# A change to a kernel

A Trainium2 kernel in raw Bass. Each change is traced through the code before it is run; then its result is given, and at the end why.

## The inputs

From the reference program:

~~~python
D_MODEL = 1024
BATCH = 1
SEQ = 512
DEPTH = 1
HEAD_DIM = 128
N_HEADS = D_MODEL // HEAD_DIM
GDN_HEADS = N_HEADS // 2
NSA_HEADS = N_HEADS - GDN_HEADS
GDN_WIDTH = GDN_HEADS * HEAD_DIM
NSA_WIDTH = NSA_HEADS * HEAD_DIM
GDN_CONV = 4
GDN_CHUNK = 64
CMP_BLOCK = 32
CMP_STRIDE = 16
SEL_BLOCK = 64
N_SELECT = 16
WINDOW = 512
Q_BLOCK = 128
D_FF = 2816
FFN_CONV = 3
N_GATES = 3
IN_SPLITS = (GDN_WIDTH, GDN_WIDTH, GDN_WIDTH, GDN_WIDTH, GDN_HEADS, GDN_HEADS,
             NSA_WIDTH, HEAD_DIM, HEAD_DIM, HEAD_DIM, HEAD_DIM, HEAD_DIM, HEAD_DIM,
             N_GATES * NSA_HEADS)
N_IN = 4 * GDN_WIDTH + 2 * GDN_HEADS + NSA_WIDTH + 6 * HEAD_DIM + N_GATES * NSA_HEADS
EPS = 1e-6
NEG_INF = -1e30
FORCE_BONUS = 1e4
CHUNK = 64
N_META = 16
META_PAD = (CHUNK - N_META % CHUNK) % CHUNK
RMS_EPS = 1e-6
GLA_HEADS = 4
GLA_DK = D_MODEL // 8
GLA_DV = D_MODEL // 4
GLA_GATE_RANK = 16
GLA_GATE_NORM = 16.0
GLA_QK = GLA_HEADS * GLA_DK
GLA_VW = GLA_HEADS * GLA_DV
def setup_inputs(seed=0):
    out = dict(first_inputs(seed))
    for name, value in second_inputs(seed + 1).items():
        if name != "x":
            out[name + "_2"] = value
    return out
def setup_inputs(seed=0):
    import zlib
    import numpy as np
    out = dict(_drawn_inputs(seed))
    spreads = {}
    factors = {'norm1_w': 4.274,
     'gdn_out_norm_w': 5.154,
     'nsa_q_norm_w': 8.0,
     'nsa_k_norm_cmp': 29.367,
     'nsa_k_norm_slc': 8.0,
     'nsa_k_norm_win': 8.0,
     'cmp_k_pos': 8.0,
     'cmp_v_pos': 61.259,
     'norm2_w': 3.692,
     'ffn_conv_b': 3.82,
     'gla_b_gate_2': 2.83,
     'gla_norm_w_2': 98.561,
     'ssd_d_2': 200.0,
     'ssd_norm_w_2': 182.304,
     'ln_final_w_2': 22.825,
     'ln_mix_w_2': 3.583,
     'ssd_conv_b_2': 32.753,
     'ln_ffn_w_2': 64.0}
    for name, (base, spread) in spreads.items():
        noise = np.random.default_rng([zlib.crc32(name.encode()), seed]).standard_normal(out[name].shape)
        drawn = base * np.exp(spread * noise) if base else spread * noise
        out[name] = __import__('jax').numpy.asarray(drawn.astype(out[name].dtype))
    for name, factor in factors.items():
        out[name] = (out[name] * factor).astype(out[name].dtype)
    return out
~~~

## The kernel

This version passes the check below. Parts that the changes do not touch are left out, as marked.

~~~python
import concourse.bass as bass
from concourse import mybir
from contextlib import ExitStack
F32 = mybir.dt.float32
R32 = mybir.dt.float32r
U32 = mybir.dt.uint32
ALU = mybir.AluOpType
ACT = mybir.ActivationFunctionType
AX = mybir.AxisListType
M, A_, S_ = ALU.mult, ALU.add, ALU.subtract
NEG = -1e30
EPS = 1e-6
class Mark:
    def __init__(self, name, sem, base):
        self.name, self.sem, self.base = name, sem, base
# ... lines 16 to 18 left out
    def wait_ge(self, mark, v):
        v += mark.base
        if v > self.met.get(mark.sem.name, 0):
            self.e.wait_ge(mark.sem, v)
            self.met[mark.sem.name] = v
    def then_inc(self, ins, mark):
        ins.then_inc(mark.sem, 1)
        self.sent[mark.name] = self.sent.get(mark.name, 0) + 1
        self.end = (mark, self.sent[mark.name])
    def settle(self):
        self.wait_ge(*self.end)
CHAINS = [
# ... lines 31 to 39 stand in the diff
    [("at_pv", 16), ("go_mm2", 8), ("ss_mm", 32)],
    [("g3_mm", 26), ("gsq_mm", 4), ("cb_mm", 4)],
    [("gall", 4), ("sg_mm", 16)],
    [("scv", 1), ("st_sq", 40)],
# ... lines 44 to 50 stand in the diff
    [("u_sr", 5), ("g1_sc", 6), ("go_hi", 4), ("gk_x", 4), ("pj_t", 16)],
    [("w1a", 10), ("g0_ex", 1), ("g2_sc", 6), ("go_c", 8), ("pj_tM", 4)],
# ... lines 53 to 66 stand in the diff
    [("dc_v", 3), ("g1_dv", 20), ("gk_c", 4), ("xd", 16)],
    [("g0_rd", 1), ("g2_dv", 20), ("gkd", 4), ("yi", 16)],
    [("g1_rd", 1), ("g3_dv", 20), ("gS0", 4), ("yp", 16)],
    [("g2_rd", 1), ("g3_rd", 1), ("gat", 4), ("yv", 16)],
# ... lines 71 to 87 left out
def weave(*gens):
    gens = [[g, n, 0.0] for g, n in gens]
    while gens:
        for x in list(gens):
            x[2] += x[1]
            while x[2] >= 1:
                x[2] -= 1
                if next(x[0], 0) == 0:
                    gens.remove(x)
                    break
                yield
def together(*gens):
    for _ in weave(*gens):
# ... lines 101 to 108 left out
def ts(e, out, a, s1, op0, s2=None, op1=None):
    if op1 is None:
        return e.tensor_scalar(out, a, s1, None, op0)
    return e.tensor_scalar(out, a, s1, s2, op0, op1)
def stt(e, out, a, x, b, op0, op1):
    return e.scalar_tensor_tensor(out=out, in0=a, scalar=x, in1=b, op0=op0, op1=op1)
def bc(ap, n):
    a = ap.unsqueeze(2)
    return a.to_broadcast([a.shape[0], a.shape[1], n])
def rep(ap, n):
    a = ap.unsqueeze(1)
    return a.to_broadcast([a.shape[0], n, a.shape[2]])
# ... lines 121 to 124 left out
CONST = {}
GT = 64
ND = 512 - GT
# ... lines 128 to 164 left out
def _plan():
# ... lines 166 to 185 left out
    want("ada", 9, 10, 2048, False)
    want("win1", 11, 12, 2048)
    want("ada", 10, 12, 2048, False)
    want("win1t", 0, 1, 2048)
    want("ada", 12, 24, 2048, False)
# ... lines 191 to 212 left out
def _build(nc, D, ctx):
    s = Sems(nc, ctx)
    def sb(name, shape, dt=F32, c=ctx):
        return c.enter_context(nc.sbuf_tensor(name, shape, dt))
    cst = sb("cst", [128, D["consts"].shape[1]])
    C = {k: cst[:, o:o + n] for k, (o, n) in CONST.items()}
# ... lines 219 to 236 left out
    bank = [ctx.enter_context(nc.psum_tensor(f"bank{i}", [128, 512], F32)) for i in range(8)]
    ident = C["ident"]
    pm = bank[7]
    xd_ = nc.dram_tensor("x_spill", (128, 8, 512), F32).ap()
    gs_ = nc.dram_tensor("gate_spill", (128, 4, 512), F32).ap()
    yd_ = nc.dram_tensor("y_spill", (128, 8, 512), F32).ap()
    gg_ = nc.dram_tensor("gla_gates", (128, 16, 512), F32).ap()
# ... lines 244 to 250 stand in the diff
                sb(f"nr_{i}", [128, 4], F32, c))
    nb = {}
    with ExitStack() as ar:
# ... lines 254 to 256 left out
    with ExitStack() as ar:
# ... lines 258 to 278 left out
        with ExitStack() as a2:
# ... lines 280 to 283 left out
            PC = sb("PC", [32, 128], F32, a2)
# ... lines 285 to 293 left out
    with ExitStack() as ar:
        x1 = sb("x1", [128, 8, 512], F32, ar)
        nb[1] = norm_bufs(1, ar)
        nb[2] = nb[1]
# ... lines 298 to 303 stand in the diff
        with ExitStack() as am:
            vt = sb("vt", [128, 4, 1024], F32, am)
            Sg = sb("Sg", [128, 8, 256], F32, am)
# ... lines 307 to 309 left out
            msk = sb("msk", [128, 1024], U32, am)
# ... lines 311 to 320 left out
        with ExitStack() as a2:
            oh = sb("oh", [128, 8, 512], R32, a2)
            ol = sb("ol", [128, 8, 512], R32, a2)
# ... lines 324 to 374 left out
    gsel = sb("gsel", [128, 2, 128], U32)
    with ExitStack() as ar:
        s_ = sb("s_", [128, 16, 128], F32, ar)
        sr = sb("sr", [128, 256], F32, ar)
        top = sb("top", [128, 16, 16], F32, ar)
        tix = sb("tix", [128, 16, 16], U32, ar)
        best = sb("best", [128, 8, 16], F32, ar)
        pix = sb("pix", [128, 8, 16], U32, ar)
        pa = sb("pa", [128, 8, 16], U32, ar)
        paf = sb("paf", [128, 2, 128], F32, ar)
        sel = sb("sel", [128, 3, 128], F32, ar)
        ijw = sb("ijw", [128, 3, 128], F32, ar)
# ... lines 387 to 400 stand in the diff
        x3 = sb("x3", [128, 8, 512], F32, ar)
        sb("past_stage0", [128, 512], F32, ar)
        hT = sb("hT", [128, 1024], F32, ar)
# ... lines 404 to 408 left out
        fin = sb("fin", [128, 8, 512], F32, ar)
        nb[4] = norm_bufs(4, ar)
    plan = _plan()
    SLOT = {(n, i): k for k, (n, i, _, _) in enumerate(plan)}
    PART = {}
    for k, e in enumerate(plan):
# ... lines 415 to 461 left out
    def end_sc(a):
        a.then_inc(a.e.activation(dots[:, 0:1], C["ones"][:, 0:1], ACT.Copy), s("sc_end"))
    def end_ve(v):
        v.then_inc(v.e.memset(dots[:, 1:2], 0.0), s("ve_end"))
    def arrive(line, k):
        line.wait_ge(s("sc_end"), k)
        line.wait_ge(s("ve_end"), k)
    def mm(p, out, pairs, start=True, stop=True, check=True):
        for i, (l, r) in enumerate(pairs):
            ins = p.e.matmul(out, l, r, start=start and i == 0, stop=stop and i == len(pairs) - 1,
                             skip_group_check=not check)
        return ins
    def mm3(p, out, pairs, start=True, stop=True, check=True):
# ... lines 475 to 492 left out
    def dense(p, name, n0, n1, per, kt, rhs, ready, place, free, sem, v0, s0=0):
# ... lines 494 to 556 left out
    def norm_table(a):
        a.then_inc(a.e.activation(dots[:, 0:1], C["ones"][:, 0:1], ACT.Sqrt), s("sc"))
# ... lines 559 to 570 left out
    def norm_roots(a, i, src):
# ... lines 572 to 576 left out
        a.then_inc(a.e.activation(dots[:, 0:1], C["ones"][:, 0:1], ACT.Sqrt), s("sc"))
# ... lines 578 to 588 left out
    def norm_mean(v, i):
        nr = nb[i][2]
        v.wait_ge(s("st_mm"), 8 + i)
        v.then_inc(ts(v.e, nr[:, :], sum_bank(i)[:, 0:4], 1.0 / 1024, M, EPS, A_), s("ve"))
        v.settle()
        v.then_inc(v.e.reciprocal(nr[:, :], nr[:, :]), s("st_rc"))
    def norm_ve(v, i, src, wcol, shift=None, out=None):
# ... lines 596 to 605 left out
        for k in range(8):
            if out is not None:
                v.then_inc(stt(v.e, out[:, k, :], src[:, k, :], wcol[:, k:k + 1], bank[6][:, :], M, M), s("fin"))
# ... lines 609 to 611 left out
            v.then_inc(stt(v.e, nq[k % 3][:, :], src[:, k, :], wcol[:, k:k + 1], bank[6][:, :], M, M), s("nq"))
# ... lines 613 to 620 left out
    def ada_ve(v, i, k0, k1):
        v.wait_ge(s("scv"), 1)
        v.wait_ge(s(f"ring{SLOT['ada', i] % 4}"), 16 * (SLOT["ada", i] // 4 + 1))
        if i >= 19 and k0 == 0:
            v.wait_ge(s("ada"), ada_at[i - 3])
# ... lines 626 to 634 left out
    def ada_pe(p, i):
# ... lines 636 to 639 left out
        p.then_inc(ins, s("ada"))
# ... lines 641 to 671 left out
    def first_ve(v):
# ... lines 673 to 678 left out
        v.wait_ge(s("ada"), 6)
# ... lines 680 to 683 left out
        v.then_inc(stt(v.e, scl[:, 0:8], modc[:, 8:16], 1.0, cc["norm1"], A_, M), s("mods"))
# ... lines 685 to 737 left out
    def units_mean(v, x):
# ... lines 739 to 742 left out
        v.then_inc(ts(v.e, ur[r, c], bank[7][r, c], f, M, EPS, A_), s("ve"))
        v.settle()
        v.then_inc(v.e.reciprocal(ur[r, c], ur[r, c]), s("u_rc"))
    def units_scale(v, x):
        for j in range(*UNITS[x]):
            src, _, fac = unit[j]
            v.wait_ge(s("u_all"), j + 1)
            v.then_inc(stt(v.e, src, src, fac, bank[4 + j % 3][:, 0:src.shape[1]], M, M), s("u_fin"))
    cmp_in = lambda w: w[:, :].rearrange("p (a n) -> p a n", a=16)
    def compress_pe(p, c, half):
# ... lines 753 to 756 left out
        p.then_inc(mm(p, bank[3][:, 0:31], [(w[:, a, :], blk[:, 16 * half + a, :]) for a in range(16)],
                      half == 0, half == 1), s("cmp_h"))
        gone("cmpw1", 2 * c + half, s("cmp_h"), 2 * c + half + 1)
    def compressed_pe(p):
# ... lines 761 to 763 left out
        p.then_inc(mm(p, bank[3][:, 0:31], [(w2[:, 0:128], hidk[:, 0:31])], check=False), s("cmp2"))
        p.then_inc(mm(p, bank[3][0:31, 128:256], [(hid[:, 0:31], w2[:, 128:256])], check=False), s("cmp2"))
# ... lines 766 to 769 left out
    def blocks_ve(v, c):
# ... lines 771 to 775 left out
        v.then_inc(v.e.tensor_tensor(blk[:, 0:16, :], src[:, :, 0:31], bc(pos[:, 0:16], 31), A_), s("ve"))
        v.then_inc(v.e.tensor_tensor(blk[:, 16:32, :], src[:, :, 1:32], bc(pos[:, 16:32], 31), A_), s("blk"))
# ... lines 778 to 781 left out
    def decay_pe(p):
# ... lines 783 to 785 left out
        p.then_inc(mm(p, bank[3][:, 0:16], [(C["upper"], g16)], check=False), s("dc_mm"))
        p.then_inc(mm(p, bank[3][:, 16:32], [(C["ones"], g16)], check=False), s("dc_mm"))
# ... lines 788 to 1076 left out
    def lane_sc(a, j):
# ... lines 1078 to 1085 left out
        for i, what in enumerate(LANE):
# ... lines 1087 to 1102 left out
            elif what == "X0":
                a.then_inc(a.e.activation(t["X"], ps, ACT.Copy), sc)
# ... lines 1105 to 1108 left out
    def lane_ve(v, j):
        t, dv = chunk(j), s(f"g{j}_dv")
        ps = quad(bank[j][:, :])
        tt = v.e.tensor_tensor
        AT, XT, Y, X = t["AT"][:, :, :], t["XT"][:, :, :], t["Y"][:, :, :], t["X"]
        for _ in range(j):
            yield
        for i, what in enumerate(LANE):
# ... lines 1117 to 1122 left out
            if what == "beta":
                v.then_inc(tt(AT, ps, Y, M), dv)
                v.then_inc(tt(Y, Y, rep(C["upper"], 4), M), s("ve"))
# ... lines 1126 to 1128 left out
            elif what == "qk":
# ... lines 1130 to 1132 left out
                v.then_inc(tt(XT, AT, rep(C["lvl0"], 4), M), s("ve"))
                v.settle()
                v.then_inc(tt(XT, rep(ident, 4), XT, S_), s(f"g{j}_rd"))
            elif what[0] == "Y":
                v.then_inc(tt(Y, ps, rep(C["lvl" + what[1]], 4), M), dv)
            elif what[0:2] == "XT":
                v.then_inc(tt(XT, XT, ps, S_), dv)
            else:
                v.then_inc(tt(X, X, ps, S_), dv)
# ... lines 1142 to 1185 left out
        ins = a.e.activation(wh[q % 2][:, c], ring[k % 4][:, c], ACT.Copy)
# ... lines 1187 to 1192 left out
        ins = v.e.tensor_tensor(wl[q % 2][:, c], ring[k % 4][:, c], wh[q % 2][:, c].bitcast(F32), S_)
# ... lines 1194 to 1213 left out
    def chain_ve(v):
        tt = v.e.tensor_tensor
        for n, step in enumerate(CHAIN):
# ... lines 1217 to 1219 left out
            for mt in range(4):
# ... lines 1221 to 1236 left out
                if n == at:
                    r = gor[:, mt, :]
                    v.wait_ge(s("go_mm"), mt + 1)
                    v.then_inc(ts(v.e, r, bank[3][:, 0:4], 1 / 128, M, EPS, A_), s("ve"))
                    v.settle()
                    v.then_inc(v.e.reciprocal(r, r), s("go_rc"))
                if n == CHAIN_AT["all", mt]:
                    v.wait_ge(s("go_all"), mt + 1)
                    v.wait_ge(s("gzl"), 16)
                    v.then_inc(stt(v.e, t["out"], t["out"], cc["gdnn"], quad(bank[3][:, :]), M, M), s("ve"))
# ... lines 1247 to 1268 left out
    def attn_pe(p):
        for n in range(51):
# ... lines 1271 to 1295 left out
            if n >= 5 and n % 3 == 2:
# ... lines 1297 to 1304 left out
                pairs = [(vcmp[0:31, :], PC[0:31, 0:128])]
                pairs += [(tm[:, j, 128 * b:128 * b + 128], PT[b][:, 128 * j:128 * j + 128])
                          for b in range(2) for j in range(mt + 1)]
                p.then_inc(mm(p, pm[:, 128:256], pairs, check=False), s("at_pv"))
# ... lines 1309 to 1339 left out
    def attn_ve(v):
# ... lines 1341 to 1345 left out
        for n in range(51):
            if n < 48:
                ps, s4 = bank[4 + n % 2], st[:, n % 8, :]
                v.wait_ge(s("at_s"), n + 1)
                v.then_inc(v.e.tensor_reduce(s4[:, 0:1], ps[:, 0:span_of(n)], AX.X, ALU.max), s("ve"))
                v.settle()
                v.then_inc(ts(v.e, s4[:, 1:2], s4[:, 0:1], -1e25, ALU.max, -SCL, M), s("at_mx"))
            if 1 <= n < 49:
# ... lines 1354 to 1357 left out
                v.then_inc(ts(v.e, s4[:, 3:4], s4[:, 2:3], 1e-30, ALU.max, gates[:, mt, 3 * h + br:3 * h + br + 1], M),
# ... lines 1359 to 1383 left out
    def mixer_ve(v):
# ... lines 1385 to 1388 left out
        v.wait_ge(s("ada"), ada_at[23])
        v.then_inc(v.e.tensor_tensor(modc[:, 16:48], pm[:, 16:48], cc["adab"][:, 16:48], A_), s("ve"))
        v.settle()
        v.then_inc(stt(v.e, scl[:, 8:16], modc[:, 32:40], 1.0, cc["norm2"], A_, M), s("ve"))
# ... lines 1393 to 1465 left out
    def res_ve(v, z, n, gate, sem):
        v.wait_ge(s("ff"), z + 1)
        v.then_inc(stt(v.e, x1[:, n, :], bank[z % 6][:, :], modc[:, gate + n:gate + n + 1], x1[:, n, :], M, A_), sem)
    def ffn_ve(v):
        arrive(v, 3)
# ... lines 1471 to 1479 left out
        for half in range(2):
            for n in range(22):
# ... lines 1482 to 1486 left out
                v.then_inc(ts(v.e, c[:, :], ps[:, :], w[:, 2:3], M, w[:, 3:4], A_), s("ve"))
                v.settle()
                v.then_inc(stt(v.e, c[:, 1:512], ps[:, 0:511], w[:, 1:2], c[:, 1:512], M, A_), s("ve"))
                v.settle()
                v.then_inc(stt(v.e, c[:, 2:512], ps[:, 0:510], w[:, 0:1], c[:, 2:512], M, A_), s("fc"))
# ... lines 1492 to 1499 left out
            for n in range(8):
                res_ve(v, 8 + 30 * half + 22 + n, n, 40, s("rd"))
                if half:
                    norm_add(v, 2, n - 1)
                if half and n == 7:
# ... lines 1505 to 1510 stand in the diff
        for i in range(4):
            w = tiles(take(p, "qk2", i), 2, 8)
            for y in range(2):
# ... lines 1514 to 1535 left out
        def decays():
            p.wait_ge(s("g2w"), 16)
            for h in range(4):
                p.wait_ge(*((s("glo"), 2) if h < 2 else (s("G"), h - 1)))
                p.then_inc(mm(p, bank[4 + h % 2][:, :], [(g2w[:, 128 * h:128 * h + 128], glo[:, 16:528])]), s("G_mm"))
            for h in range(4):
                ins = mm(p, bank[7][:, 256 + 16 * h:272 + 16 * h], [(g2w[:, 128 * h:128 * h + 128], glo[:, 0:16])],
                         check=False)
            p.then_inc(ins, s("G_mm"))
        for i in range(4):
# ... lines 1546 to 1560 left out
            p.then_inc(mm3(p, bank[6 + i % 2][:, 0:256], [(mk(k), w(k)) for k in range(8)]), s("vm_mm"))
            gone("v2", i, s("vm_mm"), i + 1)
    def gla_in_sc(a):
        arrive(a, 4)
# ... lines 1565 to 1586 left out
    def gla_in_ve(v):
# ... lines 1588 to 1594 left out
                v.then_inc(v.e.tensor_copy(km[:, n - 4, :], ps[:, 0:16]), s("ve"))
# ... lines 1596 to 1605 left out
        for h in range(4):
            v.wait_ge(s("G_mm"), h + 1)
            v.then_inc(ts(v.e, G[:, h, :], bank[4 + h % 2][:, :], cc["bgate"][:, h:h + 1], A_), s("G"))
        v.wait_ge(s("G_mm"), 5)
# ... lines 1610 to 1613 left out
        for i in range(4):
            v.wait_ge(s("vm_mm"), i + 1)
# ... lines 1616 to 1637 left out
    def logs_ve(v):
        parts = ((lt, flat(G[:, :, :])), (ltm, flat(Gm[:, :, :])))
        v.wait_ge(s("gln"), 2)
        for l, z in parts:
            v.then_inc(stt(v.e, l, z, 0.0, l, ALU.min, S_), s("ve"))
        v.settle()
        for l, z in parts:
            v.then_inc(ts(v.e, l, l, 1 / 16, M), s("ve"))
        v.settle()
        for h in range(4):
            v.then_inc(v.e.tensor_tensor_scan(G[:, h, :], C["notfirst"], lt[:, 512 * h:512 * h + 512], 0.0, M, A_),
# ... lines 1649 to 1654 left out
    def gprep_sc(a, h):
        a.wait_ge(s("gcum"), 1)
        if h:
            a.wait_ge(s("gkd_mm"), h)
# ... lines 1659 to 1668 left out
    def gprep_ve(v, h):
        tt = v.e.tensor_tensor
# ... lines 1671 to 1681 left out
        v.then_inc(tt(kn, kh, eN, M), s("gkn"))
        v.then_inc(v.e.tensor_copy(glg[h % 2][:, :].unsqueeze(2), by8(eG)[:, :, 63:64]), s("ve"))
        v.settle()
        v.then_inc(tt(by8(eN), Gh3[:, :, 63:64].to_broadcast([128, 8, 64]), Gh3, S_), s("ge_d"))
        if h:
            v.wait_ge(s("gk_t"), h)
        v.then_inc(ts(v.e, kdm[:, :], Gm[:, h, :], Gm[:, h, 15:16], S_, -1.0, M), s("gk_d"))
# ... lines 1689 to 1697 left out
    def gscan_pe(p):
# ... lines 1699 to 1718 left out
        for h in range(5):
# ... lines 1720 to 1730 left out
            if here:
# ... lines 1732 to 1736 left out
                p.then_inc(ins, s("gkd_mm"))
                p.wait_ge(s("gk_c"), h + 1)
                p.then_inc(mm(p, bank[1][:, 0:256], [(kdmt[:, :], vm[:, 256 * h:256 * h + 256])]), s("gS0_mm"))
# ... lines 1740 to 1745 left out
            if here:
                qe = E[f"qe{h % 2}"]
                p.wait_ge(s("gkn"), h + 1)
# ... lines 1749 to 1818 left out
    def gscan_ve(v):
        def scan(h, c2):
            v.wait_ge(s("gS_mm"), 4 * h + c2 + 1)
            for c in range(2 * c2, min(2 * c2 + 2, 7)):
                v.settle()
                v.then_inc(stt(v.e, Sg[:, c + 1, :], Sg[:, c, :], glg[h % 2][:, c:c + 1],
                               bank[c2 % 2][:, 256 * (c % 2):256 * (c % 2) + 256], M, A_), s("gS"))
        v.wait_ge(s("msk"), 16)
        for h in range(5):
# ... lines 1828 to 1832 left out
            if here:
                v.wait_ge(s("gkd_mm"), h + 1)
                v.then_inc(ts(v.e, kdt[:, 0, :], bank[2][:, :], C["col01"][:, 0:1], M), s("ve"))
                v.then_inc(ts(v.e, kdt[:, 1, :], bank[2][:, :], C["col01"][:, 1:2], M), s("gkd"))
# ... lines 1837 to 1857 left out
            if h:
# ... lines 1859 to 1861 left out
                v.then_inc(ts(v.e, glr[:, :], bank[5][:, 0:4], 1 / 256, M, EPS, A_), s("ve"))
# ... lines 1863 to 1884 left out
        for k in range(9):
# ... lines 1886 to 1890 left out
            if k:
                v.wait_ge(s("oh"), k)
                v.then_inc(v.e.tensor_tensor(ol[:, k - 1, :], oT[:, k - 1, :], oh[:, k - 1, :].bitcast(F32), S_), s("ol"))
# ... lines 1894 to 2129 left out
        tt = v.e.tensor_tensor
# ... lines 2131 to 2158 left out
    def decays_ve(v, T):
        tt = v.e.tensor_tensor
        x = dtx.rearrange("p (a b) -> p a b", a=5)
        a2 = al2.rearrange("p (a b) -> p a b", a=4)
        if T == 1:
# ... lines 2164 to 2167 left out
            v.then_inc(tt(dtt[:, 0:4, :], bank[4][:, 0:128].rearrange("p (a b) -> p a b", a=4), rep(cc["dtb2"], 4), A_),
                       s("ve"))
            v.then_inc(tt(dtt[0:16, 4, :], bank[4][0:16, 128:160], cc["dtb2"][0:16, :], A_), s("dt_v"))
        if T == 4:
            v.wait_ge(s("dt_x"), 2)
            v.then_inc(stt(v.e, dtt[:, :, :], dtt[:, :, :], 0.0, x, ALU.max, A_), s("ve"))
            v.then_inc(ts(v.e, eac[:, 1, :], eac[:, 0, :], -1.0, M), s("ve"))
            v.settle()
            v.then_inc(tt(av[:, 0:4, :], dtt[:, 0:4, :], rep(eac[:, 1, :], 4), M), s("ve"))
            v.then_inc(tt(av[0:16, 4, :], dtt[0:16, 4, :], eac[0:16, 1, :], M), s("ve"))
            v.settle()
            v.then_inc(ts(v.e, a2[:, :, 0:32], av[:, 0:4, :], C["col01"][:, 0:1], M), s("ve"))
            v.then_inc(ts(v.e, a2[:, :, 32:64], av[:, 0:4, :], C["col01"][:, 1:2], M), s("dt_av"))
        if T == 7:
            v.wait_ge(s("dt_c"), 2)
            v.then_inc(v.e.tensor_copy(flat(ac[:, :, :]), bank[3][:, 0:160]), s("ve"))
            v.settle()
            v.then_inc(ts(v.e, nac[:, :, :], ac[:, 0:4, :], -1.0, M), s("ve"))
            v.then_inc(tt(dtx, bank[3][:, 160:320], flat(ac[:, :, :]), S_), s("dt_v"))
        if T == 10:
# ... lines 2188 to 2191 left out
            v.then_inc(ts(v.e, t8[:, :, 0, :], x[:, 0:4, :], C["col01"][:, 0:1], M), s("ve"))
            v.then_inc(ts(v.e, t8[:, :, 1, :], x[:, 0:4, :], C["col01"][:, 1:2], M), s("ve"))
            v.then_inc(v.e.tensor_copy(te[:, 8, :], x[:, 4, :]), s("ve"))
    def scan_pe(p, t, o):
# ... lines 2196 to 2241 left out
        elif j == 3 and o in ((8, 12) if g < 3 else (8,)):
# ... lines 2243 to 2245 left out
            for n in range(4) if g == 3 else (0, 1) if o == 8 else (2, 3):
                if n >= 2 and g < 3:
                    p.wait_ge(s("yl"), 4 * g + n - 1)
                if n >= 2 and g == 3:
                    p.wait_ge(s("gbs"), 5 + n)
# ... lines 2251 to 2289 left out
    def scan_ve(v, t, o):
# ... lines 2291 to 2293 left out
        tt = v.e.tensor_tensor
        def add(c):
# ... lines 2296 to 2299 left out
            v.then_inc(tt(by_h(s1), by_h(s0), bc(eal[:, c, hs], 64), M), s("ve"))
# ... lines 2301 to 2303 left out
        def weigh(c):
            if 8 * g + c >= 1:
                v.wait_ge(s("ss_mm"), 8 * g + c)
            v.then_inc(tt(by_h(xe[(c + 1) % 2][:, :]), by_h(xsg[:, j, :]), bc(te[:, c, hs], 64), M), s("xe"))
        if o == -3 and j == 0:
# ... lines 2309 to 2312 left out
            v.then_inc(tt(by_h(xe[0][0:16, :]), by_h(xsm), bc(te[0:16, 8, hs], 64), M), s("xe"))
# ... lines 2314 to 2325 left out
        elif o == 2:
            v.wait_ge(s("sge"), t + 1)
            v.then_inc(tt(sg[:, :, :], sg[:, :, :], rep(cb[:, j, :], 8), M), s("ve"))
            v.then_inc(tt(by_h(xd[:, :]), by_h(xsg[:, j, :]), bc(dtt[:, j, hs], 64), M), s("xd"))
        elif o == 3:
            v.wait_ge(s("pi_mm"), 8 * g + 2 * j + 2)
            v.then_inc(tt(by_h(yt[:, :]), by_h(bank[6][:, :]), bc(eac[:, j, hs], 64), M), s("yi"))
            if t:
                v.wait_ge(s("msq"), t)
            v.then_inc(tt(by_h(zt[:, :]), by_h(xsg[:, j, :]), bc(cc["dsk"][:, hs], 64), M), s("ve"))
# ... lines 2336 to 2346 left out
        elif o == 6 and j == 3:
            v.wait_ge(s("msq"), t + 1)
            m = ms[:, 16 + 4 * g:20 + 4 * g]
            v.then_inc(ts(v.e, m, ms[:, 4 * g:4 * g + 4], 1 / 512, M, EPS, A_), s("ve"))
            v.settle()
            v.then_inc(v.e.reciprocal(m, m), s("mrc"))
        elif o == 7 and j == 3:
# ... lines 2354 to 2356 left out
            v.then_inc(tt(dg[:, :, :], rep(ident, 4), bc(ms[:, 32 + 4 * g:36 + 4 * g], 128), M), s("dgd"))
        elif j == 3 and fin_at(g, o):
            for n in fin_at(g, o):
                y = fin_place(g, n)
                v.wait_ge(s("yo"), 4 * g + n + 1)
                v.then_inc(stt(v.e, y[:, 1, :], fin_bank(g, n)[:, :], cc["ssdn"][:, 4 * g + n:4 * g + n + 1],
# ... lines 2363 to 2398 left out
    def out2_pe(p):
# ... lines 2400 to 2416 left out
        for k0, k1 in ((0, 7), (7, 8)):
            for n in range(2):
                for k in range(k0, k1):
                    p.wait_ge(s("ml"), k + 1)
# ... lines 2421 to 2426 left out
    def out2_sc(a):
        for i in range(6):
            next_high(a, "upssd", i)
        for n in range(8):
            a.wait_ge(s("gm"), n + 1)
            a.then_inc(a.e.activation(hh[:, n, 16:528], mt[n % 3][:, :], ACT.Copy), s("mh"))
# ... lines 2433 to 2447 left out
    def out2_ve(v):
        tt = v.e.tensor_tensor
        for i in range(6):
            next_low(v, "upssd", i)
        def lower(n):
            v.wait_ge(s("mh"), n + 1)
            v.then_inc(tt(hl[:, n, 16:528], mt[n % 3][:, :], hh[:, n, 16:528].bitcast(F32), S_), s("ml"))
# ... lines 2455 to 2526 left out
    def score_ve(v):
        arrive(v, 8)
# ... lines 2529 to 2542 left out
    def top_sc(a, j):
        w3 = sel[:, 2, :].rearrange("p (h k) -> p h k", h=8)
# ... lines 2545 to 2547 left out
        a.then_inc(a.e.activation(w3, w3, ACT.Exp), s("wex"))
        yield
    def top_ve(v, j):
        tt = v.e.tensor_tensor
        top, tix = tops[j], tixs[j]
        if j >= EARLY:
            for _ in range(3):
                yield
            v.wait_ge(s("sload"), 16 * (j - EARLY + 1))
            for n in range(16):
                top16(v, top[:, n, :], tix[:, n, :], s_[:, n, :], sr[:, 0:128])
# ... lines 2559 to 2567 stand in the diff
        for h in range(8):
            top16(v, best[:, h, :], pix[:, h, :], cand[:, h, :], sr[:, :])
            yield
        for x, (op, by) in enumerate(((ALU.logical_shift_right, 4), (ALU.bitwise_and, 15))):
            v.settle()
            v.then_inc(ts(v.e, pa[:, :, :], pix[:, :, :], by, op), s("ve"))
            v.settle()
            v.then_inc(v.e.tensor_copy(paf[:, x, :], flat(pa[:, :, :])), s("ve"))
# ... lines 2576 to 2593 stand in the diff
            yield
        w3 = sel[:, 2, :].rearrange("p (h k) -> p h k", h=8)
        v.then_inc(tt(w3, best[:, :, :], best[:, :, 0:1].to_broadcast([128, 8, 16]), S_), s("wdf"))
        v.wait_ge(s("wex"), j + 1)
        v.then_inc(v.e.tensor_reduce(red8[:, 0, :], w3, AX.X, A_), s("ve"))
# ... lines 2599 to 2605 stand in the diff
            v.then_inc(v.e.tensor_copy(gsel[0:GT, 1, :].bitcast(F32), sel[0:GT, 2, :]), s("gsel"))
        yield
    def top_sy(y, j):
        if j >= EARLY:
            y.wait_ge(s("seld"), 2 * j)
# ... lines 2611 to 2625 stand in the diff
        yield
        yield
        yield
        for t, q in quads(j):
            if t >= 3:
# ... lines 2631 to 2637 stand in the diff
        yield
    def hot_sc(a, j):
        for _ in range(5):
# ... lines 2641 to 2644 left out
        for t, q in quads(j):
# ... lines 2646 to 2648 left out
            a.wait_ge(s("ab_mm"), t + 1)
            a.then_inc(a.e.activation(place[:, :, 4 * (q % 16):4 * (q % 16) + 4].rearrange("p j t -> p t j"),
                                      quad(bank[5 + t % 3][:, :]), ACT.Copy), s("stg"))
            yield
        yield
# ... lines 2654 to 2671 stand in the diff
        for _ in range(3):
            yield
    def hot_sy(y, j):
        for _ in range(5):
            yield
        for t, q in quads(j):
            yield
            if t % 16 == 15:
                b = t // 16
                y.wait_ge(s("stg"), t + 1)
                for z in range(4):
                    y.e.dma_start(wd_[b, 16 * z:16 * z + 16].rearrange("s i x t -> i s (x t)"),
                                  stage[b % 2][:, 32 * z:32 * z + 32, :].rearrange("p (s x) t -> p s (x t)", x=2)
                                  ).then_inc(s(f"wst{b % 2}").sem, 16)
        yield
    def choose(top, hot, start):
# ... lines 2688 to 2695 stand in the diff
        yield from choose(top_idle, lambda j: hot_pe(p, j), start_pe(p))
    def choose_sc(a):
        yield from choose(lambda j: top_sc(a, j), lambda j: hot_sc(a, j), start_sc(a))
    def choose_ve(v):
        yield from choose(lambda j: top_ve(v, j), lambda j: hot_ve(v, j), start_ve(v))
    def choose_sy(y):
        yield from choose(lambda j: top_sy(y, j), lambda j: hot_sy(y, j), start_sy(y))
    def u_pe(p):
        for t in range(128):
# ... lines 2705 to 2708 left out
            mm3(p, bank[t % 4][:, 0:ND], [(w(t % 2, k), hkd(k)) for k in range(4)], stop=False)
            yield
            p.then_inc(mm3(p, bank[t % 4][:, 0:ND], [(w(t % 2, k), hkd(k)) for k in range(4, 8)], start=False), s("u_t"))
# ... lines 2712 to 2714 left out
    def u_sc(a):
        for t in range(128):
# ... lines 2717 to 2722 left out
            a.then_inc(a.e.activation(gst[t % 2][:, :], bank[t % 4][:, 0:ND], ACT.Gelu_apprx_tanh), s("ge_u"))
# ... lines 2724 to 2731 left out
    def u_sy(y):
        for t in range(128):
            if t % 2 == 0:
                loads(y, "u", t // 2, t // 2 + 1)
            yield
# ... lines 2737 to 2743 stand in the diff
        a.wait_ge(s("ssp0"), 16)
        together((u_sc(a), 1), (choose_sc(a), CHOOSE))
# ... lines 2746 to 2756 stand in the diff
        else:
            y.wait_ge(s("pl"), i - 2)
# ... lines 2759 to 2772 stand in the diff
            a.wait_ge(s("v_mm"), i - 1)
        a.then_inc(a.e.activation(ph[i % 2][:, :, :], gv[i % 3][:, :, :], ACT.Copy), s("ph"))
    def lower(v, i):
        v.wait_ge(s("ph"), i + 1)
        v.then_inc(v.e.tensor_tensor(pl[i % 2][:, :, :], gv[i % 3][:, :, :], ph[i % 2][:, :, :].bitcast(F32), S_), s("pl"))
    def turned_pe(p, x):
        for k in range(4 * x, 4 * x + 4):
            for n_, h_ in enumerate((hh, hl)):
                for half in range(2):
                    ins = p.e.matmul(bank[4][GT * half:GT * half + GT, 128 * (k % 4):128 * (k % 4) + 128],
                                     h_[:, k, 16:16 + GT].bitcast(F32), ident, start=k % 4 == 0 and n_ == 0, stop=True,
# ... lines 2784 to 2788 left out
    def gather_po(g):
# ... lines 2790 to 2792 left out
        g.wait_ge(s("wst1"), WST[1])
        for n in range(128):
            if n >= 4:
                g.wait_ge(s("gd"), n - 3)
            g.e.indirect_dma_start(ub[n % 4][:, :], None, D["urow" if n < 64 else "vrow"],
                                   bass.IndirectOffsetOnAxis(gsel[:, 0, n % 64:n % 64 + 1], 0)
                                   ).then_inc(s(f"ub{n % 4}").sem, 16)
    GATHER_AT = [range(128 * i // 60, 128 * (i + 1) // 60) if i < 60 else () for i in range(64)]
    def gather_ve(v, n):
# ... lines 2802 to 2815 left out
        if m == 0:
            v.then_inc(ts(v.e, acc[:, :], u, gwt[:, 0:1], M), s("gd"))
        else:
            v.wait_ge(s("gd"), n)
            v.then_inc(stt(v.e, acc[:, :], u, gwt[:, m:m + 1], acc[:, :], M, A_), s("gd"))
# ... lines 2821 to 2828 left out
            yield
    def start_sy(y):
        for i in range(3):
# ... lines 2832 to 2838 stand in the diff
        yield
        p.wait_ge(s("hT"), 1)
        turned_pe(p, 1)
# ... lines 2842 to 2844 left out
    def start_sc(a):
        yield
        a.wait_ge(s("wst1"), WST[1])
# ... lines 2848 to 2853 left out
        a.wait_ge(s("wst0"), WST[0])
        upper(a, 0)
        yield
    def start_ve(v):
        for _ in range(5):
            yield
        weigh(v, 0)
        weigh(v, 1)
# ... lines 2862 to 2868 stand in the diff
            p.wait_ge(s("pl"), i + 1)
            for d in range(8):
                if i == 0 and d >= 4:
# ... lines 2872 to 2876 left out
                if i == 62:
                    p.wait_ge(s("gd"), 128)
                    for x in range(2):
                        ins = mm(p, vbank[d][:, 0:GT], [(acc[:, 128 * d:128 * d + 128], ident[:, GT * x:GT * x + GT])],
# ... lines 2881 to 2899 left out
    def v_ve(v):
# ... lines 2901 to 2914 left out
        norm_ve(v, 4, x3, cc["lnfin"], out=fin)
    def v_sy(y):
# ... lines 2917 to 2922 left out
        for d in range(8):
            y.wait_ge(s("fin"), d + 1)
            y.e.dma_start(D["out"][:, d, :], fin[:, d, :]).then_inc(s("out").sem, 16)
# ... lines 2926 to 2962 left out
    def sync(e):
# ... lines 2964 to 3022 left out
        y.wait_ge(s("cv2"), 24)
# ... lines 3024 to 3031 left out
        arrive(y, 7)
# ... lines 3033 to 3053 left out
        for j in (2, 3):
            y.e.dma_start(sd_[j], flat(sall[:, IN_SALL[j], :, :])).then_inc(s(f"ssp{j % 2}").sem, 16)
        together((u_sy(y), 1), (choose_sy(y), CHOOSE))
# ... lines 3057 to 3063 stand in the diff
        block.tensor(tensor)
        block.scalar(scalar)
        block.vector(vector)
        block.sync(sync)
def _layout(I):
# ... lines 3069 to 3085 left out
    o["ada"] = tmj(g["ada_w"], 256)
# ... lines 3087 to 3167 left out
~~~

## The check

Each version is built for the chip and then run in the instruction-level simulator with its race detector on. The run must end, and the outputs must be finite and agree with the reference within bounds. A version can fail by a data race, a semaphore race, a deadlock, NaN or inf, wrong values, a read of memory that it has not written, or a refusal by the build. The simulator fills memory that was never written with NaN and refuses most reads of bytes that still belong to an earlier tile. The race detector takes semaphore waits and drains, with what follows from them, as order. Queue order serves between TensorE's matmuls and transposes, except in the row-tile case below; on another engine it does not order a compute instruction's write after an earlier compute instruction's read, whatever the distance. It also counts as data races, when nothing orders them, two engines on one PSUM bank and 32-partition quadrant, reads included; two matmuls from different row tiles of one tiling mode into one bank and quadrant; and two Pool instructions in which different Q7 cores both read or both write the same 16 partitions, the cores being counted from each operand's start partition. A wait on an engine's compute instruction covers its earlier compute instructions. Most reads of SBUF or PSUM bytes last written under another tensor's name are refused, padding included.

## Change 1, to the kernel above

~~~diff
--- before.py
+++ after.py
@@ -31,9 +31,9 @@
     [("ada_w", 2), ("w1", 24), ("at_s", 48), ("kV_mm", 3), ("ff", 68), ("qk_mm", 12), ("glo_mm", 2), ("vt_mm", 16),
      ("gk_t", 4), ("up_mm", 8), ("dt_mm", 1), ("x_mm", 48), ("gb_mm", 8), ("usk", 12), ("us", 8), ("w2", 8),
      ("wq_mm", 16), ("u_t", 128), ("v_mm", 63), ("vd", 8)],
-    [("ada", 22), ("G_mm", 5), ("vm_mm", 4), ("gkd_mm", 4), ("t_mm", 16), ("ijw_mm", 4)],
+    [("ada", 22), ("G_mm", 5), ("vm_mm", 4), ("gkd_mm", 4), ("t_mm", 16), ("ijw_mm", 2)],
     [("cmp_h", 4), ("tm_mm", 5), ("g0_mm", 26), ("co_mm", 4), ("gS0_mm", 4), ("dt_c", 2), ("dt_e", 1), ("z_mm", 32),
-     ("ab_mm", 112)],
+     ("ab_mm", 48)],
     [("u_mm", 15), ("at_t", 48), ("go_mm", 4), ("gat_mm", 4), ("tM_mm", 4)],
     [("u_all", 15), ("g1_mm", 26), ("wS_mm", 3), ("ga_mm", 16), ("tB_mm", 4)],
     [("me_mm", 1), ("cmp2", 2), ("dc_mm", 2), ("g2_mm", 26), ("go_all", 4), ("gS_mm", 16), ("tBm_mm", 4)],
@@ -44,7 +44,7 @@
     [("hi", 32), ("sco", 16), ("ge_u", 128)],
     [("sc_end", 9), ("wex", 4), ("ph", 64)],
     [("cvs", 12), ("dc_a", 4), ("at_ex", 48), ("c_o", 4), ("fs", 22), ("qk_a", 4), ("vt", 16), ("ga", 16), ("pj_x",
-     48), ("gbs", 8), ("mh", 8), ("stg", 112)],
+     48), ("gbs", 8), ("mh", 8), ("stg", 48)],
     [("hid", 2), ("me_a", 2), ("g0_sc", 6), ("go_sq", 4), ("fhi", 22), ("gln", 2), ("ge", 8), ("oh", 8), ("dt_x",
      3), ("pj_z", 32)],
     [("me_sq", 1), ("u_sq", 15), ("at_pt", 48), ("go_rt", 4), ("ge_x", 4), ("cv2s", 24)],
@@ -53,14 +53,14 @@
     [("at_hi", 16), ("gsq", 8), ("pj_tB", 4)],
     [("g1_ex", 1), ("g3_sc", 6), ("grt", 4), ("pj_tBm", 4)],
     [("g2_ex", 1), ("g3_ex", 1), ("sga", 16)],
-    [("ve", 1356), ("fin", 8)],
+    [("ve", 1216), ("fin", 8)],
     [("ada_sum", 22), ("go_rc", 4), ("r1", 8), ("fc", 44), ("qk_v", 8), ("glo", 2), ("G", 5), ("vm", 4), ("om", 8), ("up", 8), ("raw0", 2), ("dt_v", 2), ("ctm", 8), ("gm", 8), ("r2", 8), ("pq", 16), ("seld", 8),
      ("gw", 64), ("fr", 8)],
     [("mods", 1), ("nq", 32), ("wdf", 4), ("pl", 64)],
     [("h", 32), ("wsel", 4)],
-    [("ve_end", 9), ("ijw", 4)],
+    [("ve_end", 9), ("ijw", 2)],
     [("w1v", 2), ("blk", 2), ("u_rc", 5), ("at_mx", 48), ("state", 3), ("go_lo", 4), ("fg", 22), ("gcum", 1),
-     ("gkn", 4), ("ol", 8), ("cv2", 24), ("ml", 8), ("ab", 112)],
+     ("gkn", 4), ("ol", 8), ("cv2", 24), ("ml", 8), ("ab", 48)],
     [("cv", 12), ("tm", 5), ("at_p", 48), ("c_vn", 3), ("flo", 22), ("ge_d", 4), ("dt_av", 1), ("xe", 32)],
     [("u_fin", 15), ("at_lo", 16), ("go_m", 4), ("rd", 16), ("gk_d", 4), ("ss", 32)],
     [("me_v", 2), ("kc", 2), ("me_h", 1), ("g0_dv", 20), ("ge_n", 4), ("pj_cb", 4)],
@@ -244,7 +244,8 @@
     ys_ = nc.dram_tensor("ssd_spill", (12, 128, 2, 512), F32).ap()
     sd_ = nc.dram_tensor("score_spill", (4, 128, 2048), F32).ap()
     gd_ = nc.dram_tensor("gelu_spill", (64, 128, 2, ND), F32).ap()
-    wd_ = nc.dram_tensor("weight_spill", (7, 64, 128, 2, 64), F32).ap()
+    wd_ = nc.dram_tensor("weight_spill", (3, 64, 128, 2, 64), F32).ap()
+    sw_ = nc.dram_tensor("weight_scatter", (64, 2, 128, 256), F32).ap()
     def norm_bufs(i, c):
         return ([sb(f"nt{j}_{i}", [128, 512], F32, c) for j in range(2)],
                 [sb(f"nq{j}_{i}", [128, 512], F32, c) for j in range(3)],
@@ -298,6 +299,7 @@
         ffh = sb("ffh", [128, 11, 512], R32, ar)
         ffl = sb("ffl", [128, 11, 512], R32, ar)
         fcv = [sb(f"fcv{j}", [128, 512], F32, ar) for j in range(6)]
+        zeros = sb("zeros", [128, 2048], F32, ar)
     with ExitStack() as ar:
         oT = sb("oT", [128, 8, 512], F32, ar)
         qk = sb("qk", [128, 8, 512], F32, ar)
@@ -387,14 +389,19 @@
         red8 = sb("red8", [128, 2, 8], F32, ar)
         tops = [top, cols[:, 0:256].rearrange("p (n k) -> p n k", n=16), top, top]
         tixs = [tix, cst[:, 256:512].bitcast(U32).rearrange("p (n k) -> p n k", n=16), tix, tix]
-        Ah = [sb(f"Ah{j}", [128, 4, 128], F32, ar) for j in range(3)]
-        Bh = [sb(f"Bh{j}", [128, 4, 128], F32, ar) for j in range(3)]
+        Ah = [sb(f"Ah{j}", [128, 4, 128], F32, ar) for j in range(2)]
+        Bh = [sb(f"Bh{j}", [128, 4, 128], F32, ar) for j in range(2)]
+        sidx = [sb(f"sidx{j}", [128, 128], U32, ar) for j in range(2)]
+        swt = [sb(f"swt{j}", [128, 128], F32, ar) for j in range(2)]
+        sdiag = sb("sdiag", [128, 128], F32, ar)
+        stok = sb("stok", [128, 16], F32, ar)
+        sb("past_scatter", [128, 368], F32, ar)
         stage = [sb(f"stage{j}", [128, 128, 64], F32, ar) for j in range(2)]
         gst = [sb(f"gst{j}", [128, ND], F32, ar) for j in range(2)]
     cand = eq = s_[:, :, :].rearrange("p (h x) k -> p h (x k)", h=8)
     with ExitStack() as ar:
         gv = [sb(f"gv{j}", [128, 2, ND], F32, ar) for j in range(3)]
-        wv = [sb(f"wv{j}", [128, 7, 2, 64], F32, ar) for j in range(3)]
+        wv = [sb(f"wv{j}", [128, 2, ND], F32, ar) for j in range(3)]
         sb("past_choice", [128, 1936], F32, ar)
         ph = [sb(f"ph{j}", [128, 2, ND], R32, ar) for j in range(2)]
         pl = [sb(f"pl{j}", [128, 2, ND], R32, ar) for j in range(2)]
@@ -1505,6 +1512,7 @@
                     norm_mean(v, 2)
                 next_low(v, "wdn", 8 * half + n)
         norm_ve(v, 2, x1, cc["lnmix"])
+        v.wait_ge(s("zw"), 256)
         end_ve(v)
     def gla_in_pe(p):
         p.wait_ge(s("me_h"), 1)
@@ -2559,9 +2567,10 @@
                 if n % 2:
                     yield
         v.settle()
-        for h in range(8):
-            v.then_inc(tt(cand[:, h, :].rearrange("p (a b) -> p a b", a=16), bc(top[:, 2 * h, :], 16),
-                          rep(top[:, 2 * h + 1, :], 16), A_), s("ve"))
+        pairs = top[:, :, :].rearrange("p (h c) k -> p h c k", c=2)
+        v.then_inc(tt(cand[:, :, :].rearrange("p h (a b) -> p h a b", a=16),
+                      pairs[:, :, 0, :].unsqueeze(3).to_broadcast([128, 8, 16, 16]),
+                      pairs[:, :, 1, :].unsqueeze(2).to_broadcast([128, 8, 16, 16]), A_), s("ve"))
         v.settle()
         v.then_inc(v.e.tensor_copy(top[:, :, :], tix[:, :, :]), s("ve"))
         yield
@@ -2576,18 +2585,15 @@
         yield
         for c in range(2):
             v.settle()
-            for h in range(8):
-                e3 = eq[:, h, :].rearrange("p (k a) -> p k a", k=16)
-                v.then_inc(tt(e3, bc(paf[:, c, 16 * h:16 * h + 16], 16), rep(C["iota"][:, 0:16], 16), ALU.is_equal),
-                           s("ve"))
+            places = eq[:, :, :].rearrange("p h (k a) -> p (h k) a", a=16)
+            v.then_inc(tt(places, bc(paf[:, c, :], 16), rep(C["iota"][:, 0:16], 128), ALU.is_equal), s("ve"))
             yield
             v.settle()
-            for h in range(8):
-                e3 = eq[:, h, :].rearrange("p (k a) -> p k a", k=16)
-                v.then_inc(tt(e3, e3, rep(top[:, 2 * h + c, :], 16), M), s("ve"))
-            yield
-            if j and c == 0:
-                v.wait_ge(s("ijw_mm"), j)
+            e4 = eq[:, :, :].rearrange("p h (k a) -> p h k a", k=16)
+            v.then_inc(tt(e4, e4, pairs[:, :, c, :].unsqueeze(2).to_broadcast([128, 8, 16, 16]), M), s("ve"))
+            yield
+            if j == 1 and c == 0:
+                v.wait_ge(s("ijw_mm"), 1)
             v.settle()
             v.then_inc(v.e.tensor_reduce(sel[:, c, :], eq[:, :, :].rearrange("p h (k a) -> p (h k) a", a=16), AX.X, A_),
                        s("seld"))
@@ -2599,7 +2605,14 @@
         v.settle()
         v.then_inc(v.e.reciprocal(red8[:, 1, :], red8[:, 0, :]), s("ve"))
         v.settle()
-        v.then_inc(tt(w3, w3, bc(red8[:, 1, :], 16), M), s("wsel"))
+        if j in SCATTER:
+            x = SCATTER.index(j)
+            v.then_inc(tt(swt[x][:, :].rearrange("p (h k) -> p h k", h=8), w3, bc(red8[:, 1, :], 16), M), s("wsel"))
+            v.then_inc(stt(v.e, sel[:, 0, :], sel[:, 0, :], 128.0, sel[:, 1, :], M, A_), s("ve"))
+            v.settle()
+            v.then_inc(ts(v.e, sidx[x][:, :], sel[:, 0, :], 256.0, M, stok[:, x:x + 1], A_), s("scr"))
+        else:
+            v.then_inc(tt(w3, w3, bc(red8[:, 1, :], 16), M), s("wsel"))
         if j == 0:
             v.then_inc(stt(v.e, gsel[0:GT, 0, :], sel[0:GT, 0, :], 128.0, sel[0:GT, 1, :], M, A_), s("gsel"))
             v.wait_ge(s("wsel"), 1)
@@ -2611,15 +2624,42 @@
             y.wait_ge(s(f"ssp{j % 2}"), 16)
             y.e.dma_start(s_[:, :, :], sd_[j].rearrange("p (a b) -> p a b", a=16)).then_inc(s("sload").sem, 16)
         yield from top_idle(j)
+    SCATTER, HOT = (1, 2), (0, 3)
     def quads(j):
-        return [(32 * j + q - 16, q) for q in range(16 if j == 0 else 0, 32)]
-    WST = 256, 192
+        return [(q - 16, q) for q in range(16, 32)] if j == 0 else [(16 + q, q) for q in range(32)]
+    WST = 128, 64
+    def scatter_ve(v):
+        v.then_inc(v.e.tensor_tensor(sdiag[:, :], ident, C["iota"], M), s("ve"))
+        v.settle()
+        v.then_inc(v.e.tensor_reduce(stok[:, 0:1], sdiag[:, :], AX.X, A_), s("ve"))
+        v.settle()
+        v.then_inc(ts(v.e, stok[:, 1:2], stok[:, 0:1], 128.0, A_), s("ve"))
+        v.settle()
+    def cleared_po(g):
+        arrive(g, 3)
+        g.then_inc(g.e.memset(zeros[:, :], 0.0), s("zr"))
+        g.wait_ge(s("zr"), 1)
+        flat_w = sw_.rearrange("i x b t -> (i x b t)").rearrange("(p n f) -> p n f", p=128, f=2048)
+        for n in range(16):
+            g.e.dma_start(flat_w[:, n, :], zeros[:, :]).then_inc(s("zw").sem, 16)
+    def scatter_po(g):
+        cells = sw_.rearrange("i x b t -> (i x b t)").unsqueeze(1)
+        g.wait_ge(s("zw"), 256)
+        for x, j in enumerate(SCATTER):
+            g.wait_ge(s("wsel"), j + 1)
+            g.wait_ge(s("scr"), x + 1)
+            for h in range(8):
+                if h:
+                    g.wait_ge(s("scat"), 16 * (128 * x + 16 * h))
+                for k in range(16 * h, 16 * h + 16):
+                    g.e.indirect_dma_start(cells, bass.IndirectOffsetOnAxis(sidx[x][:, k:k + 1], 0), swt[x][:, k:k + 1],
+                                           None, compute_op=ALU.add).then_inc(s("scat").sem, 16)
     def hot_pe(p, j):
         yield
         yield
         p.wait_ge(s("wsel"), j + 1)
         if j:
-            p.wait_ge(s("ijw"), j)
+            p.wait_ge(s("ijw"), 1)
         for c in range(3):
             ins = tr(p, bank[4][:, 128 * c:128 * c + 128], sel[:, c, :])
         p.then_inc(ins, s("ijw_mm"))
@@ -2631,7 +2671,7 @@
                 p.wait_ge(s("stg"), t - 2)
             p.wait_ge(s("ab"), t + 1)
             for z in range(4):
-                ins = mm(p, bank[5 + t % 3][:, 128 * z:128 * z + 128], [(Ah[t % 3][:, z, :], Bh[t % 3][:, z, :])],
+                ins = mm(p, bank[5 + t % 3][:, 128 * z:128 * z + 128], [(Ah[t % 2][:, z, :], Bh[t % 2][:, z, :])],
                          start=z == 0, check=False)
             p.then_inc(ins, s("ab_mm"))
             yield
@@ -2654,18 +2694,18 @@
     def hot_ve(v, j):
         for _ in range(3):
             yield
-        v.wait_ge(s("ijw_mm"), j + 1)
+        v.wait_ge(s("ijw_mm"), HOT.index(j) + 1)
         if j:
-            v.wait_ge(s("ab"), 32 * j - 16)
+            v.wait_ge(s("ab"), 16)
         v.then_inc(v.e.tensor_copy(flat(ijw[:, :, :]), bank[4][:, 0:384]), s("ijw"))
         v.settle()
         for t, q in quads(j):
-            if t >= 3:
-                v.wait_ge(s("ab_mm"), t - 2)
-            v.e.tensor_tensor(Bh[t % 3][:, :, :], rep(C["iota"], 4), bc(ijw[:, 1, 4 * q:4 * q + 4], 128), ALU.is_equal)
+            if t >= 2:
+                v.wait_ge(s("ab_mm"), t - 1)
+            v.e.tensor_tensor(Bh[t % 2][:, :, :], rep(C["iota"], 4), bc(ijw[:, 1, 4 * q:4 * q + 4], 128), ALU.is_equal)
             for z in range(4):
                 k = 4 * q + z
-                ins = v.e.tensor_scalar(Ah[t % 3][:, z, :], C["iota"], ijw[:, 0, k:k + 1], ijw[:, 2, k:k + 1],
+                ins = v.e.tensor_scalar(Ah[t % 2][:, z, :], C["iota"], ijw[:, 0, k:k + 1], ijw[:, 2, k:k + 1],
                                         ALU.is_equal, M)
             v.then_inc(ins, s("ab"))
             yield
@@ -2688,8 +2728,9 @@
         for _ in range(8):
             yield
         yield from top(0)
-        for j in range(3):
-            yield from weave((hot(j), 1), (top(j + 1), 0.75))
+        yield from weave((hot(0), 1), (top(1), 0.75))
+        yield from top(2)
+        yield from top(3)
         yield from hot(3)
         yield from start
     def choose_pe(p):
@@ -2737,7 +2778,7 @@
             y.wait_ge(s("ge_u"), t + 1)
             y.e.dma_start(gd_[t // 2][:, t % 2, :], gst[t % 2][:, :]).then_inc(s(f"gst{t % 2}").sem, 16)
             yield
-    CHOOSE = 1.06
+    CHOOSE = 0.8
     def experts_pe(p):
         together((u_pe(p), 1), (choose_pe(p), CHOOSE))
     def experts_sc(a):
@@ -2746,11 +2787,13 @@
     def experts_ve(v):
         arrive(v, 9)
         next_low(v, "u", 0)
+        scatter_ve(v)
         together((u_ve(v), 1), (choose_ve(v), CHOOSE))
     vbank = [bank[(4 + d) % 8] for d in range(8)]
     def fetch(y, i):
         if i < 3:
-            y.wait_ge(s("ab_mm"), 112)
+            y.wait_ge(s("ab_mm"), 48)
+            y.wait_ge(s("scat"), 4096)
             for b in range(2):
                 y.wait_ge(s(f"gst{b}"), 16 * (i + 1))
                 y.wait_ge(s(f"wst{b}"), WST[b])
@@ -2759,14 +2802,13 @@
             for b in range(2):
                 y.wait_ge(s(f"gst{b}"), 16 * (i + 1))
         y.e.dma_start(gv[i % 3][:, :, :], gd_[i]).then_inc(s(f"gv{i % 3}").sem, 16)
-        y.e.dma_start(wv[i % 3][:, :, :, :].rearrange("p b x t -> p b (x t)"),
-                      wd_[:, i].rearrange("b i x t -> i b (x t)")).then_inc(s(f"gv{i % 3}").sem, 16)
+        w = wv[i % 3]
+        y.e.dma_start(w[:, :, 64:320], sw_[i].rearrange("x b t -> b x t")).then_inc(s(f"gv{i % 3}").sem, 16)
+        for b, c in enumerate((0, 320, 384)):
+            y.e.dma_start(w[:, :, c:c + 64], wd_[b, i]).then_inc(s(f"gv{i % 3}").sem, 16)
     def weigh(v, i):
-        v.wait_ge(s(f"gv{i % 3}"), 32 * (i // 3 + 1))
-        g4 = gv[i % 3][:, :, :].rearrange("p x (b t) -> p x b t", b=7)
-        for x in range(2):
-            ins = v.e.tensor_tensor(g4[:, x], g4[:, x], wv[i % 3][:, :, x, :], M)
-        v.then_inc(ins, s("gw"))
+        v.wait_ge(s(f"gv{i % 3}"), 80 * (i // 3 + 1))
+        v.then_inc(v.e.tensor_tensor(gv[i % 3][:, :, :], gv[i % 3][:, :, :], wv[i % 3][:, :, :], M), s("gw"))
     def upper(a, i):
         a.wait_ge(s("gw"), i + 1)
         if i >= 2:
@@ -2832,7 +2874,7 @@
             fetch(y, i)
         yield from start_idle()
     def start_pe(p):
-        p.wait_ge(s("ijw"), 4)
+        p.wait_ge(s("ijw"), 2)
         turned_pe(p, 0)
         yield
         yield
@@ -2862,7 +2904,7 @@
         yield
         lower(v, 0)
     def v_pe(p):
-        p.wait_ge(s("stg"), 112)
+        p.wait_ge(s("stg"), 48)
         p.wait_ge(s("hT"), 2)
         for i in range(64):
             h_, l_ = take(p, "v", i)
@@ -3057,7 +3099,9 @@
         v_sy(y)
     def pool(e):
         g = Line(e)
+        cleared_po(g)
         gprep_po(g)
+        scatter_po(g)
         gather_po(g)
     with nc.Block() as block:
         block.gpsimd(pool)
~~~

### Trace

**Step 1. The hunks in order.**
- CHAINS: `ijw_mm` 4→2, `ab_mm`, `stg` and `ab` 112→48, `ve` 1356→1216 (with `fin` 8 stacked behind it on one semaphore), `ijw` 4→2.
- DRAM: `wd_` drops from 7 to 3 blocks; new `sw_` (64, 2, 128, 256).
- SBUF: new `zeros`; `Ah`/`Bh` rings 3→2; new `sidx`, `swt`, `sdiag`, `stok`, padding; `wv` becomes [128, 2, ND].
- `ffn_ve`: a wait on `zw` 256 before `end_ve`.
- `top_ve`: three groups of eight instructions become single ones; the `ijw_mm` wait is kept for j == 1; a scatter branch fills `swt`, `sidx` and increments `scr`.
- `quads`, `WST`, `scatter_ve`, `cleared_po`, `scatter_po`, `hot_pe`, `hot_ve`, `choose`, `CHOOSE`, `fetch`, `weigh`, `start_pe`, `v_pe`, `pool`: tiles 0 and 3 keep the matmul path, tiles 1 and 2 go through Pool.

**Step 2. Hot counts.** `quads(0)` gives t = 0..15 and `quads(3)` gives t = 16..47. That is 48 increments each of `ab`, `ab_mm` and `stg`. Blocks t//16 are 0, 1, 2, with four stores each: block 0 and block 2 on `wst0` give 8·16 = 128, and block 1 on `wst1` gives 64. `WST = 128, 64` agrees. `ijw` and `ijw_mm` rise twice, and `HOT.index(3) + 1` = 2.

**Step 3. The two-slot ring.** Does t = 2 overwrite `Ah[0]` too early? It waits `ab_mm` ≥ 1, which is t = 0 complete. At t = 16 the wait is 15, t = 14 complete; at t = 47 it is 46, t = 45 complete. The slots hold. The PE waits `ab` ≥ t + 1 before reading.

**Step 4. Reuse of `sel`.** Tile 1 writes `sel[:, 0]` after `ijw_mm` ≥ 1, so the tile 0 transposes are finished. Tiles 1 and 2 have no transpose reading `sel`. Tile 3 is transposed after `wsel` ≥ 4. For bank 4, `hot_pe(3)` waits `ijw` ≥ 1, so the first copy out has completed. No open reader remains.

**Step 5. Clearing `sw_`.** It has 64·2·128·256 = 4,194,304 cells; per partition 32,768 = 16·2048, and the sixteen DMAs cover it. The memset is waited on by `zr` ≥ 1. The scatter waits `zw` ≥ 256 = 16·16, the full count. The vector waits the same before `end_ve`, so later owners of `zeros` that arrive at stage 4 are ordered.

**Step 6. Accumulating DMAs.** The DMA page of the Trainium skill says repeated destinations in one scatter lose additions, and that accumulates on the same bytes need a wait. One DMA carries one column: 128 tokens, 128 different cells. Within a head the sixteen candidates are different pairs. Between heads, h = 1 of x = 0 waits 16·16 = 256, h = 7 waits 1792; for x = 1, h = 1 waits 16·144 = 2304, each being everything issued before. At x = 1, h = 0 nothing is waited on, but tokens 128..255 of `stok[:, 1:2]` are other cells. By actual address these are disjoint. Whether the detector resolves addresses or takes the whole view is not shown.

**Step 7. The index value.** Its maximum is 16383·256 + 255 = 4,194,303, below 2^24, exact in fp32. Its meaning is `(sel0·128 + sel1)·256 + token`. In `sw_`, with order i x b t, this puts sel0 in (i x) and sel1 in b. `fetch` loads `"x b t -> b x t"`, so partition = sel1 and u tile = sel0.
What does the hot path do? `Ah` compares iota with `ijw[:, 0]` and is the stationary operand, so the output partition is sel0; `Bh` gives column sel1. `hot_sy` stores `stage[p, (s x), t]` to `wd_[b, s, i=p, x, t]`: partition = sel0, tile 2s + x = sel1. Both are multiplied into one `gv[i]`. The two layouts are transposes of each other. For a token of tile 1 that picks sel0 = 3, sel1 = 7, the weight should sit at partition 3 of tile 7 and sits at partition 7 of tile 3. Columns 64..319 are therefore wrong: a value fault.

**Step 8. The `ve` count.** `fin` shares the semaphore of `ve`, and `wait_ge` adds `mark.base`. The stacking as printed makes the base of `fin` the constant given for `ve`. The old 1356 must have been exact: a smaller real total would leave `fin` 8 unreachable, a larger one would let it through early.
Removed: `cand` 8→1 over four tiles, 28. `places` 8→1, two values of c, four tiles, 56. `e4` the same, 56. The sum is 140, and 1356 − 140 = 1216, exactly the new constant.
Added under `s("ve")`: in `scatter_ve`, the `sdiag` product, the reduce into `stok[:, 0:1]`, and the `stok[:, 1:2]` add, three. In the scatter branch, `stt(... sel[:, 0, :], 128.0, sel[:, 1, :] ...), s("ve"))` runs for j = 1 and 2, two. The `sidx` instruction goes to `scr`. The real total is 1221.

**Step 9. What 1221 against 1216 does.** `v_sy` does `y.wait_ge(s("fin"), d + 1)`, that is semaphore ≥ 1217 + d, then the DMA from `fin[:, d, :]`. After the last `ve` and before any `fin` write the semaphore already holds 1221. The waits for d = 0..4 are met with no `fin` increment at all; for d = 5 (1222) the first `fin` write suffices, and for d = 7 (1224) the third. Each output DMA is five writes ahead of its data, and nothing else in the printed lines orders it with the `stt` into `fin` in `norm_ve`. All increments come in order from the vector engine, so this surfaces as an unordered read and write of `fin`. A read of bytes of an older tensor could also be how it surfaces. Lines 71 to 87 and 2926 to 2962 are left out; a count assertion there would turn it into a refusal, but none is printed.

**Step 10. Remaining places.** `weigh` waits 80 = 5·16 per use, matching one `gv`, one `sw_` and three `wd_` loads. Columns 0, 64..319, 320 and 384 cover 448. `scat` 4096 = 256·16. The 4-D tensor operands have partition plus three dims. `stok` is settled before its use as a pointer scalar. `scatter_po` waits on the vector for `wsel` ≤ 3 and `scr` ≤ 2, which the vector supplies without `scatter_po`; no cycle appears.

**Step 11. Weighing.** Two faults stand: transposed scatter cells (values, compared only at the end) and the `fin` base that is five short (output DMAs unordered with the vector writes). The second should be met before any comparison. The forecast is a data race on `fin`, with a count refusal or a stale read as nearby alternatives.

Verdict before the run: it fails with a data race (chance of passing: 4 in 100).

### Result

The version read memory that it had not written, or went out of bounds.

~~~text
RuntimeError: Attempt to read data for sbuf tensor fin (id: 265) accessed memory that's potentially conflicting with
  - ub0 (line 216, 
~~~

## Trying a fix

Steps 8 and 9 found it: `fin` starts at 1216 while 1221 `ve` increments precede it, so an output DMA reads `fin` bytes last written as `ub0`; the message is cut after `line 216, `. Step 7's transposed scatter index would show next, so its operands are exchanged too.

~~~diff
--- before.py
+++ after.py
@@ -54,5 +54,5 @@
     [("g1_ex", 1), ("g3_sc", 6), ("grt", 4), ("pj_tBm", 4)],
     [("g2_ex", 1), ("g3_ex", 1), ("sga", 16)],
-    [("ve", 1216), ("fin", 8)],
+    [("ve", 1221), ("fin", 8)],
     [("ada_sum", 22), ("go_rc", 4), ("r1", 8), ("fc", 44), ("qk_v", 8), ("glo", 2), ("G", 5), ("vm", 4), ("om", 8), ("up", 8), ("raw0", 2), ("dt_v", 2), ("ctm", 8), ("gm", 8), ("r2", 8), ("pq", 16), ("seld", 8),
      ("gw", 64), ("fr", 8)],
@@ -2609,5 +2609,5 @@
             x = SCATTER.index(j)
             v.then_inc(tt(swt[x][:, :].rearrange("p (h k) -> p h k", h=8), w3, bc(red8[:, 1, :], 16), M), s("wsel"))
-            v.then_inc(stt(v.e, sel[:, 0, :], sel[:, 0, :], 128.0, sel[:, 1, :], M, A_), s("ve"))
+            v.then_inc(stt(v.e, sel[:, 0, :], sel[:, 1, :], 128.0, sel[:, 0, :], M, A_), s("ve"))
             v.settle()
             v.then_inc(ts(v.e, sidx[x][:, :], sel[:, 0, :], 256.0, M, stok[:, x:x + 1], A_), s("scr"))
~~~

With base 1221 the wait for `fin` block d asks for 1222 + d, met only by its own write. The exchanged operands put `sel[:, 1, :]` in the tile and `sel[:, 0, :]` in the partition, as the matmul path does; the largest index is unchanged. No space or increment is added. The risks are a `ve` increment miscounted beyond the printed lines, and a race report between accumulating DMAs without a wait. A pass is more likely than not. Chance of passing: 77 in 100.

The patched version passed the check.

The run confirms that the two edits together satisfy the check; the patched version was not run on a chip. It cures both faults: each `fin` wait needs its own write again, and the scattered cells follow the matmul path. The order that the first kernel had is restored, none is added beyond it, and no part of the change is given up. The exchanged operands had no run of their own, so it is not proven that the check would refuse the old operand order. That the old order transposes the cells is read from the code alone.

## Why change 1 failed

The deciding rule is in the check's statement: most reads of SBUF or PSUM bytes last written under another tensor's name are refused. The order that kept the output DMAs clear of it comes from `v += mark.base`: each wait on `fin` asks for exactly its own `fin` write only while the base equals the real number of `ve` increments. Before the change, 1356 was that number.

The second fault has its rule in the kernel: both paths feed one product in `weigh`, so both must put sel0 on the partition and sel1 in the tile.

On a chip. The early wait would do harm too: it is the only order printed between the vector's write and the DMA, so the output could receive stale bytes (not run).

The trace in hindsight. Steps 8 and 9 found the cause and their numbers recount correctly. The error is in how step 9 ended and step 11 ranked: "this surfaces as an unordered read and write of `fin`". It was assumed that the race detector would speak first. A race needs both accesses, and at the first early wait the `fin` write need not exist yet. `fin` has no earlier writer in the printed code, and `gather_po` comes last on Pool, so the DMA can meet foreign bytes at once. Step 9 mentioned such a read and left it as an alternative.

Step 7's transposed cells were real in the code, and the patched version exchanges the operands. The failing run stopped before any comparison of values, and no run had the transposed index with the right base, so its effect alone was not shown.

To carry over. When two counters are stacked on one semaphore, recount the lower one for added increments as well as removed ones. If its constant is short, ask what the released reader finds in the bytes at that moment before forecasting a race.
